# A change to a kernel

A Trainium2 kernel in raw Bass. Each change is traced through the code before it is run; then its result is given, and at the end why.

## The inputs

From the reference program:

~~~python
D_MODEL = 1024
BATCH = 1
SEQ = 2048
DEPTH = 1
MIX_WIDTH = D_MODEL
RET_WIDTH = MIX_WIDTH // 2
CONV_WIDTH = MIX_WIDTH - RET_WIDTH
RET_HEADS = 4
RET_HEAD_DIM = RET_WIDTH // RET_HEADS
CHUNK = 128
CONV_KERNEL = 31
MEM_LEN = 256
XATTN_HEADS = 4
XATTN_HEAD_DIM = D_MODEL // XATTN_HEADS
D_FF = 4 * D_MODEL
ROPE_THETA = 10000.0
EPS = 1e-6
IN_COLS = 4 * RET_WIDTH + 2 * CONV_WIDTH
kernel_name = "hybrid_retention_conformer_xattn_block"
_drawn_inputs = setup_inputs
def setup_inputs(seed: int = 0) -> dict:
    key = jax.random.key(seed)
    ks = jax.random.split(key, 24)
    f32 = jnp.float32
    def nrm(k, shape, scale):
        return jax.random.normal(k, shape, f32) * scale
    def gain(k, shape):
        return 1.0 + 0.05 * jax.random.normal(k, shape, f32)
    g0 = 1.0 - 2.0 ** (-5.0 - np.arange(RET_HEADS, dtype=np.float32))
    base_logit = jnp.asarray(np.log(g0) - np.log1p(-g0), f32)
    return {
        "x": jax.random.normal(ks[0], (BATCH, SEQ, D_MODEL), f32),
        "mem": jax.random.normal(ks[1], (BATCH, MEM_LEN, D_MODEL), f32),
        "positions": jnp.broadcast_to(jnp.arange(SEQ, dtype=jnp.int32), (BATCH, SEQ)),
        "mix_norm_w": gain(ks[2], (DEPTH, D_MODEL)),
        "w_in": nrm(ks[3], (DEPTH, D_MODEL, IN_COLS), D_MODEL ** -0.5),
        "ret_decay_f": base_logit[None] + 0.1 * jax.random.normal(ks[4], (DEPTH, RET_HEADS), f32),
        "ret_decay_b": base_logit[None] + 0.1 * jax.random.normal(ks[5], (DEPTH, RET_HEADS), f32),
        "ret_gn_w": gain(ks[6], (DEPTH, RET_WIDTH)),
        "ret_gn_b": nrm(ks[7], (DEPTH, RET_WIDTH), 0.02),
        "conv_w": nrm(ks[8], (DEPTH, CONV_KERNEL, 1, CONV_WIDTH), CONV_KERNEL ** -0.5),
        "conv_b": nrm(ks[9], (DEPTH, CONV_WIDTH), 0.02),
        "conv_ln_w": gain(ks[10], (DEPTH, CONV_WIDTH)),
        "conv_ln_b": nrm(ks[11], (DEPTH, CONV_WIDTH), 0.02),
        "w_out": nrm(ks[12], (DEPTH, MIX_WIDTH, D_MODEL), MIX_WIDTH ** -0.5),
        "xattn_norm_w": gain(ks[13], (DEPTH, D_MODEL)),
        "mem_norm_w": gain(ks[14], (DEPTH, D_MODEL)),
        "w_xq": nrm(ks[15], (DEPTH, D_MODEL, D_MODEL), D_MODEL ** -0.5),
        "w_xkv": nrm(ks[16], (DEPTH, D_MODEL, 2 * D_MODEL), D_MODEL ** -0.5),
        "w_xo": nrm(ks[17], (DEPTH, D_MODEL, D_MODEL), D_MODEL ** -0.5),
        "mlp_norm_w": gain(ks[18], (DEPTH, D_MODEL)),
        "w_ff1": nrm(ks[19], (DEPTH, D_MODEL, D_FF), D_MODEL ** -0.5),
        "w_ff2": nrm(ks[20], (DEPTH, D_FF, D_MODEL), D_FF ** -0.5),
        "final_norm_w": gain(ks[21], (D_MODEL,)),
    }
def setup_inputs(seed=0):
    import zlib
    import numpy as np
    out = dict(_drawn_inputs(seed))
    spreads = {}
    factors = {'ret_gn_w': 2.829,
     'ret_gn_b': 7.245,
     'conv_b': 3.812,
     'conv_ln_b': 6.903,
     'xattn_norm_w': 8.0,
     'mem_norm_w': 8.0,
     'mlp_norm_w': 6.601}
    for name, (base, spread) in spreads.items():
        noise = np.random.default_rng([zlib.crc32(name.encode()), seed]).standard_normal(out[name].shape)
        drawn = base * np.exp(spread * noise) if base else spread * noise
        out[name] = __import__('jax').numpy.asarray(drawn.astype(out[name].dtype))
    for name, factor in factors.items():
        out[name] = (out[name] * factor).astype(out[name].dtype)
    return out
~~~

## The kernel

This version passes the check below. Parts that the changes do not touch are left out, as marked.

~~~python
from contextlib import ExitStack
import numpy as np
import concourse.bass as bass
from concourse import mybir
F32 = mybir.dt.float32
F32R = mybir.dt.float32r
I32 = mybir.dt.int32
ALU = mybir.AluOpType
ACT = mybir.ActivationFunctionType
AX = mybir.AxisListType
P = 128
ROPE_THETA = 10000.0
EPS = 1e-6
MAGIC = 1.5 * 2.0 ** 23
TWO_PI_PARTS = (6.28125, 0.0019340515136718750, 1.2556440196931362e-06)
def build(nc, x, mem, positions, mix_norm_w, w_in, ret_decay_f, ret_decay_b, ret_gn_w, ret_gn_b,
          conv_w, conv_b, conv_ln_w, conv_ln_b, w_out, xattn_norm_w, mem_norm_w,
          w_xq, w_xkv, w_xo, mlp_norm_w, w_ff1, w_ff2, final_norm_w, rope_freq, out):
    S, D = x.shape[1], x.shape[2]
    M = mem.shape[1]
    KT = D // P
    NC = 512
    NS = S // NC
    HALF = S // 2
    NH = HALF // NC
    R = ret_gn_w.shape[1]
    CW = conv_b.shape[1]
    CT = CW // P
    TAPS = conv_w.shape[1]
    PAD = TAPS // 2
    HEADS = ret_decay_f.shape[1]
    HD = R // HEADS
    CH = S // P
    XH = 4
    XHD = D // XH
    FF = w_ff1.shape[2]
    FG = FF // D
    KSCALE = float(HD) ** -0.5
    XSCALE = float(XHD) ** -0.5
    assert HD == P and CT == HEADS == XH == NS == 4 and KT == 8 and NH == 2 and M == 2 * P and TAPS == 31
    G_MEM = NS * KT
    G_PROJ = G_MEM + KT
    PROJ = [("a", 16, 4), ("V", 0, 1), ("b", 20, 4), ("V", 1, 1), ("q", 0, 4), ("K", 0, 1),
            ("k", 4, 4), ("K", 1, 1), ("v", 8, 4), ("g", 12, 4)]
    GP = sum(b[2] for b in PROJ)
    BP = len(PROJ)
    CUM = [sum(b[2] for b in PROJ[:i]) for i in range(BP + 1)]
    G_HALF0 = G_PROJ + HEADS * GP
    G_XQ = NH * KT
    G_XO = G_XQ + XH * 8
    G_FF = G_XO + NH * KT
    G_PER_HALF = G_FF + FG * 2 * NH * KT
    J_HALF0 = HEADS * BP
    J_XQ, J_XO, J_FF = KT, 2 * KT, 3 * KT
    J_PER_HALF = J_FF + FG * 2 * KT
    N_PER_HALF = KT + FG * KT
    H_XQ, H_XO, H_FF = 16, 32, 48
    H_PER_HALF = H_FF + FG * 16
    Q_PER_HALF = 48
    xT_d = nc.dram_tensor("xT_d", [KT, P, NS, NC], F32).ap()
    proj_d = nc.dram_tensor("proj_d", [16, P, S], F32).ap()
    conv_d = nc.dram_tensor("conv_d", [CT, P, S], F32).ap()
    y_d = nc.dram_tensor("y_d", [KT, P, S], F32).ap()
    k_d = nc.dram_tensor("k_d", [KT, P, 2, M], F32).ap()
    v_d = nc.dram_tensor("v_d", [KT, P, 2, M], F32).ap()
    tab_d = nc.dram_tensor("tab_d", [2, P, S], F32).ap()
    es = ExitStack()
    with es:
        def sem(name):
            return es.enter_context(nc.semaphore(name))
        def alloc(stack, name, shape, dt):
            return stack.enter_context(nc.sbuf_tensor(name, shape, dt))
        ident = alloc(es, "ident", [P, P], F32)
        mean_mat = alloc(es, "mean_mat", [P, P], F32)
        sel = alloc(es, "sel", [P, P], F32)
        vec = alloc(es, "vec", [P, 60], F32)
        taps = alloc(es, "taps", [P, TAPS * CT], F32)
        cols = alloc(es, "cols", [P, 8], F32)
        eps, freq, half_pi, io_c = cols[:, 0:1], cols[:, 1:2], cols[:, 2:3], cols[:, 3:5]
        dec = alloc(es, "dec", [P, 2, HEADS], F32)
        lg = alloc(es, "lg", [P, 6, 2, HEADS], F32)
        zeta = alloc(es, "zeta", [P, 2, HEADS], F32)
        gch = alloc(es, "gch", [P, 2, HEADS], F32)
        junk = alloc(es, "junk", [P, 8], F32)
        mx, nb, sm, ri = (alloc(es, n, [P, 8], F32) for n in ("mx", "nb", "sm", "ri"))
        alloc(es, "to_4096", [P, 40], F32)
        wraw = alloc(es, "wraw", [P, 2, KT, P], F32)
        whi = alloc(es, "whi", [P, 2, KT, P], F32R)
        wlo = alloc(es, "wlo", [P, 2, KT, P], F32R)
        V_MIX, V_MEM, V_XN, V_MLP, V_FIN, V_CB, V_LNW, V_LNB, V_GNW, V_GNB = 0, 8, 16, 24, 32, 40, 44, 48, 52, 56
        ps = es.enter_context(nc.psum_tensor("ps", [P, 8, NC], F32))
        with ExitStack() as s1:
            xhi = alloc(s1, "xhi", [P, KT, NS, NC], F32R)
            xlo = alloc(s1, "xlo", [P, KT, NS, NC], F32R)
            rs = alloc(s1, "rs", [P, NS, NC], F32)
            rsm = alloc(s1, "rsm", [P, M], F32)
            mhi = alloc(s1, "mhi", [P, KT, M], F32R)
            mlo = alloc(s1, "mlo", [P, KT, M], F32R)
            with ExitStack() as s0:
                xt = alloc(s0, "xt", [P, 2, 4, D // 2], F32)
                memt = alloc(s0, "memt", [P, 2, D], F32)
                gap = alloc(s0, "gap", [P, NC + 2 * PAD], F32)
                xf = alloc(s0, "xf", [P, 4, NC], F32)
                sq0 = alloc(s0, "sq0", [P, 2, NC], F32)
                vrow, trow = xf[:, 0, 0:P], xf[:, 1, 0:P]
            kz = alloc(s1, "kz", [P, 4, M], F32)
            khl = alloc(s1, "khl", [P, 4, 2, M], F32R)
            ang = alloc(s1, "ang", [P, NC], F32)
            turns = alloc(s1, "turns", [P, NC], F32)
            pos_i = alloc(s1, "pos_i", [P, NC], I32)
            upad = alloc(s1, "upad", [P, S + 2 * PAD], F32)
            acc = alloc(s1, "acc", [P, S], F32)
            st = alloc(s1, "st", [P, NS, NC], F32)
        with ExitStack() as s2:
            def b2(name, shape=(P, S), dt=F32):
                return alloc(s2, name, list(shape), dt)
            qb_, qsb, vb, gb = (b2(n) for n in ("q_in", "q_sw", "v_in", "g_in"))
            q_rot_b, k_rot_b, q_f, q_b = (b2(n) for n in ("q_rot", "k_rot", "q_f", "q_b"))
            k_tok, v_tok, v_f, v_b = (b2(n, (P, CH, P)) for n in ("k_tok", "v_tok", "v_f", "v_b"))
            sT = b2("sT", (P, CH, P))
            io_t = sT[:, 0:3, :]
            y_b = b2("y_b", (P, NS, NC))
            st_f = b2("st_f", (P, CH, P))
            dmask = b2("dmask", (P, HEADS, P))
            xi_f, xi_b = b2("xi_f", (P, HEADS, P)), b2("xi_b", (P, HEADS, P))
            rec = b2("rec", (P, NC))
            st_b = b2("st_b", (P, CH, P))
            io_s = b2("io_s", (P, 2, P))
            cos_t, sin_t = b2("cos_t"), b2("sin_t")
            kb_, ksb = b2("k_in"), b2("k_sw")
            sg = b2("sg", (P, NS, NC))
            w1 = b2("w1", (P, 2, NC))
            cv = b2("cv", (P, CT, NC))
            cv_w = b2("cv_w", (P, 2, NC))
            cv_r = b2("cv_r", (P, NC))
        with ExitStack() as s3:
            def b3(name, shape, dt=F32, stack=s3):
                return alloc(stack, name, list(shape), dt)
            with ExitStack() as over:
                y_stage = b3("y_stage", (P, KT, NH, NC), F32, over)
            bhi, ahi, alo = (b3(n, (P, KT, NH, NC), F32R) for n in ("bhi", "ahi", "alo"))
            with ExitStack() as over:
                zfin = b3("zfin", (P, KT, NH, NC), F32, over)
            blo = b3("blo", (P, KT, NH, NC), F32R)
            res = b3("res", (P, KT, NH, NC))
            kh = b3("kh", (P, 2, 2, M), F32R)
            vh = b3("vh", (P, 2, 2, 2, P), F32R)
            with ExitStack() as over:
                rows = b3("rows", (P, 2, D), F32, over)
            pth, ptl = b3("pth", (P, 2, NC), F32R), b3("ptl", (P, 2, NC), F32R)
            rstd = b3("rstd", (P, NH, NC))
            sq = b3("sq", (P, 2, NC))
            ssq = b3("ssq", (P, NH, NC))
            z = b3("z", (P, 2, NC))
            pr = sq[:, :, :].rearrange("p u (t m) -> p u t m", t=2)
            Y_ORDER = [4, 5, 6, 7, 0, 1, 2, 3]
        phase = sem("phase")
        passed = sem("passed")
        consts = sem("consts")
        vec_in, vec_mm, vec_ok = sem("vec_in"), sem("vec_mm"), sem("vec_ok")
        w_full = [sem("w_full0"), sem("w_full1")]
        w_scaled = sem("w_scaled")
        w_hi = sem("w_hi")
        w_ready = sem("w_ready")
        mm_done = sem("mm_done")
        bank_free = sem("bank_free")
        x_in = [sem("x_in0"), sem("x_in1")]
        mem_in = sem("mem_in")
        hi0, sq0_done, ssq_done = sem("hi0"), sem("sq0_done"), sem("ssq_done")
        xf_done = sem("xf_done")
        xf_st = [sem(f"xf_st{n}") for n in range(4)]
        stat_mm, stat_sq, stat_rc = sem("stat_mm"), sem("stat_sq"), sem("stat_rc")
        sig_done, u_done, pad_ok = sem("sig_done"), sem("u_done"), sem("pad_ok")
        conv_step, acc_st = sem("conv_step"), sem("acc_st")
        st_st = [sem(f"st_st{n}") for n in range(NS)]
        kv_hi, kv_lo, vt_mm0 = sem("kv_hi"), sem("kv_lo"), sem("vt_mm0")
        kv_st = [sem(f"kv_st{n}") for n in range(4)]
        G0 = 4
        def released(eng, g):
            eng.wait_ge(bank_free, g + 1 + G0)
        def wait_alone(eng, which, value):
            eng.wait_ge(which, value)
            eng.sem_inc(passed, 1)
        def leave_phase(eng):
            eng.drain().then_inc(phase, 1)
        def end_phase(eng, n):
            leave_phase(eng)
            eng.wait_ge(phase, 5 * n)
        def start_at_one(eng, *semaphores):
            for which in semaphores:
                eng.sem_inc(which, 1)
        block = es.enter_context(nc.Block())
        l_q, l_qs, l_k, l_ks, l_v, l_g = (sem(n) for n in ("l_q", "l_qs", "l_k", "l_ks", "l_v", "l_g"))
        tab_in, tab, tab_sin, tab_st = (sem(n) for n in ("tab_in", "tab", "tab_sin", "tab_st"))
        dec_in, iot, dec_dve, dec_act = (sem(n) for n in ("dec_in", "iot", "dec_dve", "dec_act"))
        l_tab, dpos, dlin, zero_st = sem("l_tab"), sem("dpos"), sem("dlin"), sem("zero_st")
        p_qs, p_ks, p_qf = sem("p_qs"), sem("p_ks"), sem("p_qf")
        r_q, r_k, q_rot, k_rot = sem("r_q"), sem("r_k"), sem("q_rotd"), sem("k_rotd")
        kt_mm, vt_mm, kt_ev, vt_ev = sem("kt_mm"), sem("vt_mm"), sem("kt_ev"), sem("vt_ev")
        v2 = sem("v2")
        kvf_mm, kvb_mm, f_scan, b_scan = sem("kvf_mm"), sem("kvb_mm"), sem("f_scan"), sem("b_scan")
        s_mm, s_ev, y_mm, y_ev = sem("s_mm"), sem("s_ev"), sem("y_mm"), sem("y_ev")
        me_mm, cen, sqd, va_mm, std = sem("me_mm"), sem("cen"), sem("sqd"), sem("va_mm"), sem("std")
        rc, bc_mm, y_mul, y_aff, y_out = (sem(n) for n in ("rc", "bc_mm", "y_mul", "y_aff", "y_out"))
        sgd, gate, y_st = sem("sgd"), sem("gate"), sem("y_st")
        c_in, c_me, c_cen, c_sq, c_va, c_std, c_rc, c_mul, c_gat, c_sig, c_out, c_st = (
            sem(n) for n in ("c_in", "c_me", "c_cen", "c_sq", "c_va", "c_std", "c_rc", "c_mul", "c_gat", "c_sig", "c_out", "c_st"))
        y_in = [sem(f"y_in{k}") for k in range(KT)]
        r_in = [sem(f"r_in{k}") for k in range(KT)]
        ysp_hi, ysp_lo = sem("ysp_hi"), sem("ysp_lo")
        hi_done, lo_done, z_up = sem("hi_done"), sem("lo_done"), sem("z_up")
        sq_done, ss_zero, ss_done = sem("sq_done"), sem("ss_zero"), sem("ss_done")
        n_mm, n_sq, n_rc = sem("n_mm"), sem("n_sq"), sem("n_rc")
        kv_in = sem("kv_in")
        sc_mm, mx_done, nb_done, p_exp, ri_done, p_nrm = (sem(n) for n in ("sc_mm", "mx_done", "nb_done", "p_exp", "ri_done", "p_nrm"))
        pt_mm, pt_hi, pt_lo, o_hi = (sem(n) for n in ("pt_mm", "pt_hi", "pt_lo", "o_hi"))
        zf, f_tr, f_cp = sem("zf"), sem("f_tr"), sem("f_cp")
        f_st = [sem("f_st0"), sem("f_st1")]
        @block.sync
        def _(sp):
            start_at_one(sp, *xf_st)
            def load_weights(j, slot, src):
                sp.wait_ge(w_ready, j + 1)
                sp.dma_start(wraw[:, slot, :, :], src.rearrange("(k p) m -> p k m", p=P)).then_inc(w_full[slot], 16)
            xr = x.rearrange("b (n s p) d -> n p (b s) d", s=4, p=P)
            for s in range(2):
                sp.dma_start(xt[:, s, :, :], xr[0, :, :, s * (D // 2):(s + 1) * (D // 2)]).then_inc(x_in[s], 16)
            sp.wait_ge(x_in[0], 16)
            sp.dma_start(memt[:, :, :], mem.rearrange("b (s p) d -> p (b s) d", p=P)).then_inc(mem_in, 16)
            sp.dma_start(freq[:, :], rope_freq).then_inc(tab_in, 16)
            sp.dma_start(dec[:, 0, :], ret_decay_f[0:1, :].to_broadcast([P, HEADS])).then_inc(dec_in, 16)
            sp.dma_start(dec[:, 1, :], ret_decay_b[0:1, :].to_broadcast([P, HEADS])).then_inc(dec_in, 16)
            def proj_weights(c, b):
                kind, col, _ = PROJ[b]
                if kind == "K":
                    src = w_xkv[0, :, bass.ds((2 * c + col) * P, P)]
                elif kind == "V":
                    src = w_xkv[0, :, bass.ds((KT + 2 * c + col) * P, P)]
                else:
                    src = w_in[0, :, bass.ds((c + col) * P, P)]
                load_weights(BP * c + b, b % 2, src)
            proj_weights(0, 0)
            proj_weights(0, 1)
            with sp.Fori(0, NS) as n:
                for k in range(KT):
                    sp.wait_ge(xf_done, KT * n + k + 1)
                    sp.dma_start(xT_d[k, :, n, :], xf[:, k % 4, :]).then_inc(xf_st[k % 4], 16)
            for b in range(2, BP):
                proj_weights(0, b)
            with sp.Fori(1, HEADS) as c:
                for b in range(BP):
                    proj_weights(c, b)
            for s in range(4):
                sp.wait_ge(xf_st[s], 1 + 16 * NS * KT // 4)
            H2 = P // 2
            def load_k(h):
                sp.dma_start(kb_[:, :], proj_d[4 + h]).then_inc(l_k, 16)
                sp.dma_start(ksb[0:H2, :], proj_d[4 + h, H2:P]).then_inc(l_ks, 16)
                sp.dma_start(ksb[H2:P, :], proj_d[4 + h, 0:H2]).then_inc(l_ks, 16)
            def load_v(h):
                sp.dma_start(vb[:, :], proj_d[8 + h]).then_inc(l_v, 16)
            def load_q(h):
                sp.dma_start(qb_[:, :], proj_d[h]).then_inc(l_q, 16)
                sp.dma_start(qsb[0:H2, :], proj_d[h, H2:P]).then_inc(l_qs, 16)
                sp.dma_start(qsb[H2:P, :], proj_d[h, 0:H2]).then_inc(l_qs, 16)
            def load_g(h):
                sp.dma_start(gb[:, :], proj_d[12 + h]).then_inc(l_g, 16)
            def load_conv(n):
                sp.dma_start(cv[:, :, :], conv_chunk(conv_d, n)).then_inc(c_in, 16)
            def conv_chunk(d, n):
                return d[:, :, n * NC:(n + 1) * NC].rearrange("c p n -> p c n")
            sp.wait_ge(mm_done, G_PROJ + GP * (HEADS - 1) + CUM[8])
            sp.wait_ge(tab_st, 1 + 32 * HEADS)
            sp.dma_start(sin_t[:, :], tab_d[0]).then_inc(l_tab, 16)
            sp.dma_start(cos_t[:, :], tab_d[1]).then_inc(l_tab, 16)
            for n in range(4):
                sp.wait_ge(kv_st[n], 1 + 16 * HEADS)
            for n in range(NS):
                sp.wait_ge(st_st[n], 1 + 16 * 4)
            load_k(0)
            sp.wait_ge(mm_done, G_HALF0)
            load_v(0)
            load_q(0)
            load_g(0)
            for n in range(NS):
                sp.wait_ge(st_st[n], 1 + 16 * 4 * HEADS)
            sp.wait_ge(acc_st, 1 + 16 * HEADS)
            leave_phase(sp)
            sp.wait_ge(phase, 5 * 1)
            load_conv(0)
            for s in range(2):
                load_weights(J_HALF0 + s, s, w_out[0, :, s * P:(s + 1) * P])
            sp.wait_ge(k_rot, 1)
            load_k(1)
            sp.wait_ge(vt_mm, 4)
            load_v(1)
            sp.wait_ge(q_rot, 1)
            load_q(1)
            for h in range(HEADS):
                if h + 1 < HEADS:
                    sp.wait_ge(gate, 4 * (h + 1))
                    load_g(h + 1)
                if h + 2 < HEADS:
                    sp.wait_ge(k_rot, h + 2)
                    load_k(h + 2)
                    sp.wait_ge(vt_mm, 4 * (h + 2))
                    load_v(h + 2)
                    sp.wait_ge(q_rot, h + 2)
                    load_q(h + 2)
                if h + 1 == HEADS:
                    sp.wait_ge(q_rot, HEADS)
                    sp.wait_ge(vt_mm, 4 * HEADS)
                    sp.wait_ge(gate, 4 * HEADS)
                    sp.wait_ge(y_st, 16 * (HEADS - 1))
                    for k in Y_ORDER[:KT - 1]:
                        sp.dma_start(y_stage[:, k, :, :].rearrange("p a b -> p (a b)"), y_d[k, :, 0:HALF]).then_inc(y_in[k], 16)
                sp.wait_ge(y_out, 4 * (h + 1))
                n = NH if h + 1 == HEADS else 0
                sp.dma_start(y_d[h, :, n * NC:S], y_b[:, n:NS, :].rearrange("p a b -> p (a b)")).then_inc(y_st, 16)
                sp.wait_ge(c_out, CT * (h + 1))
                sp.dma_start(conv_chunk(y_d[HEADS:HEADS + CT], h), cv[:, :, :]).then_inc(c_st, 16)
                if h + 1 < HEADS:
                    sp.wait_ge(c_st, 16 * (h + 1))
                    load_conv(h + 1)
            sp.wait_ge(y_st, 16 * HEADS)
            sp.wait_ge(c_st, 16 * HEADS)
            leave_phase(sp)
            for h in range(2):
                J = J_HALF0 + J_PER_HALF * h
                with sp.Fori(1 - h, KT // 2) as i:
                    for s in range(2):
                        load_weights(J + 2 * i + s, s, w_out[0, :, bass.ds((2 * i + s) * P, P)])
                with sp.Fori(0, KT // 2) as i:
                    for s in range(2):
                        load_weights(J + J_XQ + 2 * i + s, s, w_xq[0, :, bass.ds((2 * i + s) * P, P)])
                with sp.Fori(0, KT // 2) as i:
                    for s in range(2):
                        load_weights(J + J_XO + 2 * i + s, s, w_xo[0, :, bass.ds((2 * i + s) * P, P)])
                with sp.Fori(0, FG) as g:
                    with sp.Fori(0, KT // 2) as i:
                        for s in range(2):
# ... lines 342 to 348 left out
        def _(pool):
# ... lines 350 to 375 left out
            def proj_split(c, b):
                first = isinstance(c, int) and b < 2
                used = G_PROJ + GP * c + (CUM[b - 1] if b >= 2 else CUM[BP - 1 + b] - GP)
                split_weights(BP * c + b, 16 * (5 * c + b // 2) + 16, b % 2, None if first else used,
                              V_MEM if PROJ[b][0] in "KV" else V_MIX, BP * c + b)
# ... lines 381 to 394 left out
            def swapped_k(h):
                pool.wait_ge(l_ks, 32 * h + 32)
                pool.tensor_tensor(ksb[:, :], ksb[:, :], sin_t[:, :], ALU.mult).then_inc(p_ks, 1)
            def swapped_q(h):
                pool.wait_ge(l_qs, 32 * h + 32)
                pool.tensor_tensor(qsb[:, :], qsb[:, :], sin_t[:, :], ALU.mult).then_inc(p_qs, 1)
            def decayed_q(h):
                pool.wait_ge(q_rot, h + 1)
                if not isinstance(h, int) or h:
                    pool.wait_ge(y_mm, 4 * h)
                for dst, xi in ((q_f, xi_f), (q_b, xi_b)):
                    pool.tensor_tensor(dst[:, :].rearrange("p (c q) -> p c q", q=P),
                                       q_rot_b[:, :].rearrange("p (c q) -> p c q", q=P),
                                       xi[:, bass.ds(h, 1), :].to_broadcast([P, CH, P]), ALU.mult).then_inc(p_qf, 1)
            def silu(h):
                for i in range(4):
                    pool.wait_ge(sgd, 4 * h + i + 1)
                    pool.tensor_tensor(sg[:, i, :], gb[:, i * NC:(i + 1) * NC], sg[:, i, :], ALU.mult).then_inc(gate, 1)
            def gated(h):
                for i in range(4):
                    pool.wait_ge(gate, 4 * h + i + 1)
                    pool.wait_ge(y_aff, 4 * h + i + 1)
                    dst = y_stage[:, HEADS - 1, i, :] if isinstance(h, int) and h == HEADS - 1 and i < NH else y_b[:, i, :]
                    pool.tensor_tensor(dst, y_b[:, i, :], sg[:, i, :], ALU.mult).then_inc(y_out, 1)
            def conv_silu(h):
                for c in range(CT):
                    pool.wait_ge(c_sig, CT * h + c + 1)
                    pool.tensor_tensor(cv[:, c, :], cv[:, c, :], (w1 if c < 2 else cv_w)[:, c % 2, :], ALU.mult).then_inc(c_out, 1)
# ... lines 423 to 459 left out
            for h in range(2):
                J = J_HALF0 + J_PER_HALF * h
                G = G_HALF0 + G_PER_HALF * h
                N = J_HALF0 + N_PER_HALF * h
                L = 16 * (J_HALF0 // 2) + 16 * (J_PER_HALF // 2) * h + 16
# ... lines 465 to 486 left out
        def _(pe):
# ... lines 488 to 501 left out
            def bank_ready(g):
                pe.wait_ge(bank_free, g + 1)
# ... lines 504 to 549 left out
            def key_tokens(h):
                pe.wait_ge(k_rot, h + 1)
                for i in range(4):
                    for c in range(4):
                        cc = 4 * i + c
                        last = pe.transpose(ps[:, 4 + i, c * P:(c + 1) * P], k_rot_b[:, cc * P:(cc + 1) * P], ident[:, :])
                    last.then_inc(kt_mm, 1)
            def value_tokens(h):
                pe.wait_ge(l_v, 16 * h + 16)
                for i in range(4):
                    pe.wait_ge(kt_ev, 4 * h + i + 1)
                    for c in range(4):
                        cc = 4 * i + c
                        last = pe.transpose(ps[:, 4 + i, c * P:(c + 1) * P], vb[:, cc * P:(cc + 1) * P], ident[:, :])
                    last.then_inc(vt_mm, 1)
# ... lines 565 to 604 left out
            def norms(h):
                pe.wait_ge(c_in, 16 * h + 16)
                pe.wait_ge(cen, 4 * h + 4)
                for c in range(CT):
                    last = pe.matmul(ps[:, 1, :], mean_mat[:, :], cv[:, c, :], start=(c == 0), stop=(c == CT - 1))
                last.then_inc(c_me, 1)
                for i in range(4):
                    pe.wait_ge(sqd, 4 * h + i + 1)
                    pe.matmul(ps[32 * i:32 * i + 32, 0, :], mean_mat[:, 0:32], w1[:, i % 2, :], start=True, stop=True).then_inc(va_mm, 1)
                for c in range(CT):
                    pe.wait_ge(c_sq, CT * h + c + 1)
                    pe.matmul(ps[:, 2, :], mean_mat[:, :], cv_w[:, c % 2, :], start=(c == 0), stop=(c == CT - 1)).then_inc(c_va, 1)
            def spread(h):
                pe.wait_ge(rc, h + 1)
                for i in range(4):
                    pe.matmul(ps[:, 4 + i, :], sel[32 * i:32 * i + 32, :], rec[32 * i:32 * i + 32, :], start=True, stop=True).then_inc(bc_mm, 1)
# ... lines 621 to 633 left out
            def stats(h, count, first):
                pe.wait_ge(ss_done, 2 + count)
                if first is not None:
                    first()
                for n in range(NH):
                    pe.matmul(ps[:, 4 + n, :], mean_mat[:, :], ssq[:, n, :], start=True, stop=True).then_inc(n_mm, 1)
            for h in range(2):
                G = G_HALF0 + G_PER_HALF * h
                J = J_HALF0 + J_PER_HALF * h
                H = H_PER_HALF * h
                def product(i, g, j, hi, lo, ready, order=range(KT)):
                    for s in range(2):
                        for n in range(NH):
                            bank_ready(g + 4 * i + 2 * s + n)
                            gemm(2 * s + n, s, lambda k: hi[:, k, n, :], lambda k: lo[:, k, n, :], NC,
                                 ready if s == 0 and n == 0 else None, order, j + 2 * i + s if n == 0 else None)
                def mix(i, h=h, ready=None):
                    product(i, G_HALF0 + G_PER_HALF * h, J_HALF0 + J_PER_HALF * h, ahi, alo, ready, Y_ORDER)
                def split_done(k, h=h):
                    pe.wait_ge(ysp_lo, KT * h + Y_ORDER.index(k) + 1)
# ... lines 654 to 658 left out
                with pe.Fori(0, XH) as hh:
                    for r in range(2):
                        for n in range(NH):
                            bank_ready(G + G_XQ + 8 * hh + 2 * r + n)
                            gemm(2 * r + n, r, lambda k: bhi[:, k, n, :], lambda k: blo[:, k, n, :], NC,
                                 (lambda k: pe.wait_ge(lo_done, H + 2 * k + 2)) if r == n == 0 else None,
                                 block=J + J_XQ + 2 * hh + r if n == 0 else None)
                    U = 16 * h + 4 * hh
                    pe.wait_ge(kv_in, 128 * h + 32 * hh + 32)
                    def scores(u):
# ... lines 669 to 671 left out
                        for t in range(2):
                            o = ps[:, 4 + u % 2, t * M:(t + 1) * M]
                            tt = 2 * (u % 2) + t
                            for r in range(2):
                                a, b = (q[:, 6 + r, n, tt * P:(tt + 1) * P] for q in (ahi, alo))
                                pe.matmul(o, a, kh[:, r, 0, :], start=(r == 0), stop=False)
                                pe.matmul(o, a, kh[:, r, 1, :], start=False, stop=False)
                                last = pe.matmul(o, b, kh[:, r, 0, :], start=False, stop=(r == 1))
                        last.then_inc(sc_mm, 1)
                    def turn_probs(u):
                        pe.wait_ge(p_nrm, 2 * U + 2 * u + 2)
                        pe.wait_ge(pt_lo, U + u + 1)
                        for m in range(2):
                            for t in range(2):
                                last = pe.transpose(ps[:, 6 + u % 2, (2 * m + t) * P:(2 * m + t + 1) * P],
                                                    pr[:, u % 2, t, m * P:(m + 1) * P], ident[:, :])
                        last.then_inc(pt_mm, 1)
                    def outputs(n):
                        pe.wait_ge(pt_lo, U + 2 * n + 4)
                        for d in range(2):
                            bank_ready(G + G_XQ + 8 * hh + 4 + 2 * n + d)
                            o = ps[:, 2 * n + d, :]
                            for m in range(2):
                                pe.matmul(o, vh[:, d, 0, m, :], pth[:, m, :], start=(m == 0), stop=False)
                                pe.matmul(o, vh[:, d, 0, m, :], ptl[:, m, :], start=False, stop=False)
                                last = pe.matmul(o, vh[:, d, 1, m, :], pth[:, m, :], start=False, stop=(m == 1))
                            last.then_inc(mm_done, 1)
# ... lines 699 to 709 left out
                with pe.Fori(0, KT // 2) as i:
                    product(i, G + G_XO, J + J_XO, ahi, alo, lambda k: released(pe, G + G_XQ + 8 * (k // 2) + 6 + k % 2))
                stats(h, Q_PER_HALF * h + 32, lambda: pe.wait_ge(p_exp, 32 * h + 32 + 4))
                with pe.Fori(0, FG) as g:
                    with pe.Fori(0, KT // 2) as i:
                        product(i, G + G_FF + 32 * g, J + J_FF + 16 * g, bhi, blo,
                                lambda k: pe.wait_ge(lo_done, H + H_XO + 2 * k + 2))
                    with pe.Fori(0, KT // 2) as i:
                        product(i, G + G_FF + 32 * g + 16, J + J_FF + 16 * g + KT, ahi, alo,
                                lambda k: pe.wait_ge(lo_done, H + H_FF + 16 * g + 2 * k + 2))
                stats(h, Q_PER_HALF * h + 48, lambda: pe.wait_ge(n_sq, 6 * h + 4))
# ... lines 721 to 735 left out
        def _(act):
# ... lines 737 to 773 left out
            with act.Fori(0, HEADS) as c:
                G = G_PROJ + GP * c
                def last_of(b):
                    released(act, G + CUM[b + 1] - 1)
                def store_proj(b, tile):
                    for n in range(NS):
                        released(act, G + CUM[b] + n)
                        act.dma_start(proj_d[tile + c, :, n * NC:(n + 1) * NC], st[:, n, :]).then_inc(st_st[n], 16)
                def high(b, slot):
                    act.wait_ge(kv_st[slot], 1 + 16 * c)
                    if slot < 2:
                        act.wait_ge(vt_mm0, 2 * c + slot + 1)
                        act.activation(khl[:, slot, 0, :], ps[:, 6 + slot, 0:M], ACT.Copy).then_inc(kv_hi, 1)
                    else:
                        last_of(b)
                        act.activation(khl[:, slot, 0, :], kz[:, slot, :], ACT.Copy).then_inc(kv_hi, 1)
                def store_kv(slot, order):
                    act.wait_ge(kv_lo, 1 + 4 * c + order + 1)
                    dst = (v_d if slot < 2 else k_d)[2 * c + slot % 2]
                    act.dma_start(dst, khl[:, slot, :, :].bitcast(F32)).then_inc(kv_st[slot], 16)
# ... lines 794 to 826 left out
            def key_evac(h):
                act.wait_ge(kvb_mm, 4 * h)
                for i in range(4):
                    act.wait_ge(kt_mm, 4 * h + i + 1)
                    act.activation(k_tok[:, 4 * i:4 * i + 4, :].rearrange("p c d -> p (c d)"), ps[:, 4 + i, :], ACT.Copy).then_inc(kt_ev, 1)
            def value_evac(h):
                act.wait_ge(y_mm, 4 * h)
                for i in range(4):
                    act.wait_ge(vt_mm, 4 * h + i + 1)
                    act.activation(v_tok[:, 4 * i:4 * i + 4, :].rearrange("p c d -> p (c d)"), ps[:, 4 + i, :], ACT.Copy).then_inc(vt_ev, 1)
            def weighted_values(h):
                act.wait_ge(vt_ev, 4 * h + 4)
                if not isinstance(h, int) or h:
                    wait_alone(act, kvb_mm, 4 * h)
                act.activation(v_f[:, :, :], v_tok[:, :, :], ACT.Copy, scale=zeta[:, 0, bass.ds(h, 1)]).then_inc(v2, 1)
                act.activation(v_b[:, :, :], v_tok[:, :, :], ACT.Copy, scale=zeta[:, 1, bass.ds(h, 1)]).then_inc(v2, 1)
            def affine(h):
                for i in range(4):
                    wait_alone(act, y_mul, 1 + 4 * h + i + 1)
                    act.activation(y_b[:, i, :], y_b[:, i, :], ACT.Identity, bias=vec[:, bass.ds(V_GNB + h, 1)],
                                   scale=vec[:, bass.ds(V_GNW + h, 1)]).then_inc(y_aff, 1)
            def gates(h):
                act.wait_ge(l_g, 16 * h + 16)
                act.wait_ge(y_out, 4 * h)
                for i in range(4):
                    act.activation(sg[:, i, :], gb[:, i * NC:(i + 1) * NC], ACT.Sigmoid).then_inc(sgd, 1)
                act.wait_ge(y_st, 16 * h)
                for i in range(4):
                    act.wait_ge(y_mm, 4 * h + i + 1)
                    act.activation(y_b[:, i, :], ps[:, 4 + i, :], ACT.Copy).then_inc(y_ev, 1)
# ... lines 857 to 874 left out
            def conv_gates(h):
                for c in range(CT):
                    w, b = vec[:, V_LNW + c:V_LNW + c + 1], vec[:, V_LNB + c:V_LNB + c + 1]
                    act.wait_ge(c_mul, CT * h + c + 1)
                    act.activation((w1 if c < 2 else cv_w)[:, c % 2, :], cv[:, c, :], ACT.Sigmoid, bias=b, scale=w).then_inc(c_gat, 1)
                for c in range(CT):
                    w, b = vec[:, V_LNW + c:V_LNW + c + 1], vec[:, V_LNB + c:V_LNB + c + 1]
                    act.wait_ge(c_gat, CT * h + c + 1)
                    act.activation(cv[:, c, :], cv[:, c, :], ACT.Identity, bias=b, scale=w).then_inc(c_sig, 1)
# ... lines 884 to 911 left out
            def split_high(h, tiles):
                for k in tiles:
                    if k != HEADS - 1:
                        act.wait_ge(y_in[k], 16 * h + 16)
                    elif h == 0:
                        act.wait_ge(y_out, 4 * (HEADS - 1) + NH)
                    else:
                        act.wait_ge(y_in[k], 16)
                    act.activation(ahi[:, k, :, :], y_stage[:, k, :, :], ACT.Copy).then_inc(ysp_hi, 1)
            def load_residual(k, h):
                act.dma_start(res[:, k, :, :], xT_d[k, :, bass.ds(2 * h, 2), :]).then_inc(r_in[k], 16)
# ... lines 923 to 929 left out
            for h in range(2):
                G = G_HALF0 + G_PER_HALF * h
                H = H_PER_HALF * h
                Q = Q_PER_HALF * h
                def residual(i, u, hb, qb):
                    for s in range(2):
                        for n in range(NH):
                            e = 4 * i + 2 * s + n
                            released(act, u + 4 * i + 2 * s + n)
                            act.activation(bhi[:, 2 * i + s, n, :], res[:, 2 * i + s, n, :], ACT.Copy).then_inc(hi_done, 1)
                            wait_alone(act, ss_done, qb + e + 1)
                            act.activation(sq[:, n, :], res[:, 2 * i + s, n, :], ACT.Square).then_inc(sq_done, 1)
                def norm_sqrt(count):
                    for n in range(NH):
                        act.wait_ge(n_mm, 6 * h + count + n + 1)
                        act.activation(rstd[:, n, :], ps[:, 4 + n, :], ACT.Sqrt, bias=eps[:, :], scale=P / D).then_inc(n_sq, 1)
# ... lines 946 to 948 left out
                with act.Fori(0, XH) as hh:
                    U = 16 * h + 4 * hh
# ... lines 951 to 954 left out
                    for r in range(2):
                        for n in range(NH):
                            e = 4 * hh + 2 * r + n
                            released(act, G + G_XQ + 8 * hh + 2 * r + n)
                            act.activation(ahi[:, 6 + r, n, :], z[:, n, :], ACT.Copy).then_inc(hi_done, 1)
                    def o_high(n):
                        for d in range(2):
                            act.wait_ge(mm_done, G + G_XQ + 8 * hh + 4 + 2 * n + d + 1)
                            act.activation(ahi[:, 2 * hh + d, n, :], ps[:, 2 * n + d, :], ACT.Copy).then_inc(o_hi, 1)
                    def exponents(u):
                        act.wait_ge(nb_done, U + u + 1)
                        for t in range(2):
                            c = 2 * u + t
                            act.activation(pr[:, u % 2, t, :], ps[:, 4 + u % 2, t * M:(t + 1) * M], ACT.Exp, bias=nb[:, c:c + 1],
                                           scale=XSCALE, accum_out=sm[:, c:c + 1]).then_inc(p_exp, 1)
                    def probs_high(u):
                        act.wait_ge(pt_mm, U + u + 1)
                        act.activation(pth[:, :, (u % 2) * M:(u % 2 + 1) * M],
                                       ps[:, 6 + u % 2, :].rearrange("p (m k) -> p m k", m=2), ACT.Copy).then_inc(pt_hi, 1)
# ... lines 974 to 989 left out
                def hidden_high(g):
                    with act.Fori(0, KT // 2) as i:
                        for s in range(2):
                            for n in range(NH):
                                e = 4 * i + 2 * s + n
                                act.wait_ge(z_up, 64 * h + 16 * g + e + 1)
                                act.activation(ahi[:, 2 * i + s, n, :], z[:, n, :], ACT.Copy).then_inc(hi_done, 1)
                with act.Fori(0, FG - 1) as g:
                    hidden_high(g)
# ... lines 999 to 1034 left out
        def _(dve):
# ... lines 1036 to 1039 left out
            def step(ins, n):
                ins.then_inc(dec_dve, 1)
                dve.wait_ge(dec_dve, n)
# ... lines 1043 to 1080 left out
            with dve.Fori(0, HEADS) as c:
                G = G_PROJ + GP * c
                def evac(b, n, dst):
                    g = CUM[b] + n
                    dve.wait_ge(mm_done, G + g + 1)
                    dve.tensor_tensor(dst, ps[:, g % 4, :], rs[:, n, :], ALU.mult).then_inc(bank_free, 1)
                def evac_kv(b, slot):
                    g = CUM[b]
                    dve.wait_ge(mm_done, G + g + 1)
                    dve.tensor_tensor(kz[:, slot, :], ps[:, g % 4, 0:M], rsm[:, :], ALU.mult).then_inc(bank_free, 1)
                def low(slot, order):
                    dve.wait_ge(kv_hi, 4 * c + order + 1)
                    src = ps[:, 6 + slot, 0:M] if slot < 2 else kz[:, slot, :]
                    dve.tensor_tensor(khl[:, slot, 1, :], src, khl[:, slot, 0, :], ALU.subtract).then_inc(kv_lo, 1)
# ... lines 1095 to 1111 left out
                def turn(m, ins):
                    ins.then_inc(tab, 1)
                    dve.wait_ge(tab, 9 * c + m + 1)
# ... lines 1115 to 1155 left out
            def decay_masks():
                dve.wait_ge(iot, 5)
                dve.tensor_scalar(io_t[:, 1, :], io_t[:, 0, :], 0.0, None, ALU.max).then_inc(dpos, 1)
                dve.wait_ge(dpos, 1)
                step(dve.tensor_scalar(io_t[:, 2, :], io_t[:, 0, :], 0.0, -1.0, ALU.min, ALU.mult), 10)
                for h in range(HEADS):
                    dve.tensor_scalar(dmask[:, h, :], io_t[:, 1, :], lg[:, 5, 0, h:h + 1], None, ALU.mult).then_inc(dlin, 1)
                    dve.wait_ge(dlin, h + 1)
                    step(dve.scalar_tensor_tensor(out=dmask[:, h, :], in0=io_t[:, 2, :], scalar=lg[:, 5, 1, h:h + 1],
                                                  in1=dmask[:, h, :], op0=ALU.mult, op1=ALU.add), 11 + h)
                dve.wait_ge(dec_act, 2 + 4 * HEADS + 1)
                step(dve.tensor_scalar(zeta[:, :, :], zeta[:, :, :], KSCALE, None, ALU.mult), 11 + HEADS)
            def rotate_k(h):
                dve.wait_ge(l_k, 16 * h + 16)
                dve.tensor_tensor(kb_[:, :], kb_[:, :], cos_t[:, :], ALU.mult).then_inc(r_k, 1)
                dve.wait_ge(r_k, h + 1)
                dve.wait_ge(p_ks, h + 1)
                dve.tensor_tensor(k_rot_b[:, :], kb_[:, :], ksb[:, :], ALU.add).then_inc(k_rot, 1)
            def rotate_q(h):
                dve.wait_ge(l_q, 16 * h + 16)
                dve.tensor_tensor(qb_[:, :], qb_[:, :], cos_t[:, :], ALU.mult).then_inc(r_q, 1)
                dve.wait_ge(r_q, h + 1)
                dve.wait_ge(p_qs, h + 1)
                dve.tensor_tensor(q_rot_b[:, :], qb_[:, :], qsb[:, :], ALU.add).then_inc(q_rot, 1)
# ... lines 1180 to 1196 left out
            def masked_scores(h):
                for i in range(4):
                    dve.wait_ge(s_mm, 4 * h + i + 1)
                    dve.tensor_tensor(sT[:, 4 * i:4 * i + 4, :], ps[:, i, :].rearrange("p (c q) -> p c q", c=4),
                                      dmask[:, h, :].unsqueeze(1).to_broadcast([P, 4, P]), ALU.mult).then_inc(s_ev, 1)
# ... lines 1202 to 1214 left out
            def conv_norm(h):
                dve.wait_ge(c_std, 1 + h + 1)
                dve.reciprocal(cv_r[:, :], cv_r[:, :]).then_inc(c_rc, 1)
                dve.wait_ge(c_rc, h + 1)
                for c in range(CT):
                    dve.tensor_tensor(cv[:, c, :], cv[:, c, :], cv_r[:, :], ALU.mult).then_inc(c_mul, 1)
            def split_low(h, tiles):
                for k in tiles:
                    dve.wait_ge(ysp_hi, KT * h + Y_ORDER.index(k) + 1)
                    dve.tensor_tensor(alo[:, k, :, :], y_stage[:, k, :, :], ahi[:, k, :, :], ALU.subtract).then_inc(ysp_lo, 1)
            dve.wait_ge(l_tab, 32)
            rotate_k(0)
# ... lines 1227 to 1233 left out
            def next_rotation(h):
                dve.wait_ge(s_mm, 4 * h + 4)
                dve.wait_ge(p_qf, 2 * h + 2)
                rotate_k(h + 1)
                rotate_q(h + 1)
# ... lines 1239 to 1259 left out
            for h in range(2):
                G = G_HALF0 + G_PER_HALF * h
                H = H_PER_HALF * h
                Q = Q_PER_HALF * h
                def residual(i, g, hb, qb):
                    for s in range(2):
                        for n in range(NH):
                            e = 4 * i + 2 * s + n
                            m = 2 * i + s
                            dve.wait_ge(mm_done, g + e + 1)
                            dve.tensor_tensor(res[:, m, n, :], ps[:, 2 * s + n, :], res[:, m, n, :], ALU.add).then_inc(bank_free, 1)
                            dve.wait_ge(hi_done, hb + e + 1)
                            dve.tensor_tensor(blo[:, m, n, :], res[:, m, n, :], bhi[:, m, n, :], ALU.subtract).then_inc(lo_done, 1)
                            dve.wait_ge(sq_done, qb + e + 1)
                            dve.wait_ge(ss_done, qb + e + 1)
                            dve.tensor_tensor(ssq[:, n, :], ssq[:, n, :], sq[:, n, :], ALU.add).then_inc(ss_done, 1)
                def norm_recip(count):
                    for n in range(NH):
                        dve.wait_ge(n_sq, 6 * h + count + n + 1)
                        dve.reciprocal(rstd[:, n, :], rstd[:, n, :]).then_inc(n_rc, 1)
                    dve.wait_ge(n_rc, 6 * h + count + 2)
                def zero_sums(count, h=h):
                    dve.memset(ssq[:, :, :], 0.0).then_inc(ss_zero, 1)
                    wait_alone(dve, ss_zero, 3 * h + count + 1)
                def first_sums(h):
                    zero_sums(0, h)
                    for k in range(KT):
                        wait_alone(dve, r_in[k], 16 * h + 16)
# ... lines 1288 to 1293 left out
                with dve.Fori(0, XH) as hh:
                    U = 16 * h + 4 * hh
                    for r in range(2):
                        for n in range(NH):
# ... lines 1298 to 1300 left out
                            dve.wait_ge(hi_done, H + H_XQ + 4 * hh + e + 1)
                            dve.tensor_tensor(alo[:, 6 + r, n, :], z[:, n, :], ahi[:, 6 + r, n, :], ALU.subtract).then_inc(lo_done, 1)
                    def row_max(u):
                        c = slice(2 * u, 2 * u + 2)
                        dve.wait_ge(sc_mm, U + u + 1)
                        dve.tensor_reduce(mx[:, c], ps[:, 4 + u % 2, :].rearrange("p (t m) -> p t m", t=2), AX.X, ALU.max).then_inc(mx_done, 1)
                        dve.wait_ge(mx_done, U + u + 1)
                        dve.tensor_scalar(nb[:, c], mx[:, c], -XSCALE, None, ALU.mult).then_inc(nb_done, 1)
                    def normalise(u):
                        dve.wait_ge(p_exp, 2 * U + 2 * u + 6)
                        dve.reciprocal(ri[:, 2 * u:2 * u + 2], sm[:, 2 * u:2 * u + 2]).then_inc(ri_done, 1)
                        dve.wait_ge(ri_done, U + u + 1)
                        for t in range(2):
                            dve.tensor_scalar(pr[:, u % 2, t, :], pr[:, u % 2, t, :], ri[:, 2 * u + t:2 * u + t + 1], None,
                                              ALU.mult).then_inc(p_nrm, 1)
                    def probs_low(u):
                        cols = slice((u % 2) * M, (u % 2 + 1) * M)
                        dve.wait_ge(pt_hi, U + u + 1)
                        dve.tensor_tensor(ptl[:, :, cols], ps[:, 6 + u % 2, :].rearrange("p (m k) -> p m k", m=2),
                                          pth[:, :, cols], ALU.subtract).then_inc(pt_lo, 1)
                    def o_low(n):
                        for d in range(2):
                            dve.wait_ge(o_hi, 16 * h + 4 * hh + 2 * n + d + 1)
                            dve.tensor_tensor(alo[:, 2 * hh + d, n, :], ps[:, 2 * n + d, :], ahi[:, 2 * hh + d, n, :],
                                              ALU.subtract).then_inc(bank_free, 1)
                    row_max(0)
# ... lines 1327 to 1343 left out
                def hidden(g):
                    with dve.Fori(0, KT // 2) as i:
                        for s in range(2):
                            for n in range(NH):
# ... lines 1348 to 1354 left out
                                dve.wait_ge(hi_done, H + H_FF + 16 * g + e + 1)
                                dve.tensor_tensor(alo[:, 2 * i + s, n, :], z[:, n, :], ahi[:, 2 * i + s, n, :],
                                                  ALU.subtract).then_inc(lo_done, 1)
                def add_hidden(g, squares):
# ... lines 1359 to 1377 left out
                def final_norm(k, n):
                    dve.scalar_tensor_tensor(out=zfin[:, k, n, :], in0=res[:, k, n, :], scalar=vec[:, V_FIN + k:V_FIN + k + 1],
                                             in1=rstd[:, n, :], op0=ALU.mult, op1=ALU.mult).then_inc(zf, 1)
# ... lines 1381 to 1396 left out
_INS = ['x', 'mem', 'positions', 'mix_norm_w', 'w_in', 'ret_decay_f', 'ret_decay_b', 'ret_gn_w', 'ret_gn_b',
        'conv_w', 'conv_b', 'conv_ln_w', 'conv_ln_b', 'w_out', 'xattn_norm_w', 'mem_norm_w',
        'w_xq', 'w_xkv', 'w_xo', 'mlp_norm_w', 'w_ff1', 'w_ff2', 'final_norm_w']
def kernel(**inputs):
# ... lines 1401 to 1404 left out
    for name in _INS:
        a = np.ascontiguousarray(inputs[name])
        arrays[f"in_{name}"] = a
        args.append(nc.dram_tensor(f"in_{name}", a.shape, mybir.dt.from_np(a.dtype), kind="ExternalInput").ap())
# ... lines 1409 to 1411 left out
    args.append(nc.dram_tensor("rope_freq", (2 * half, 1), F32, kind="ExternalInput").ap())
    out = nc.dram_tensor("out", (1, 2048, 1024), F32, kind="ExternalOutput").ap()
# ... lines 1414 to 1417 left out
~~~

## The check

Each version is built for the chip and then run in the instruction-level simulator with its race detector on. The run must end, and the outputs must be finite and agree with the reference within bounds. A version can fail by a data race, a semaphore race, a deadlock, NaN or inf, wrong values, a read of memory that it has not written, or a refusal by the build. The simulator fills memory that was never written with NaN and refuses most reads of bytes that still belong to an earlier tile. The race detector takes semaphore waits and drains, with what follows from them, as order. Queue order serves between TensorE's matmuls and transposes, except in the row-tile case below; on another engine it does not order a compute instruction's write after an earlier compute instruction's read, whatever the distance. It also counts as data races, when nothing orders them, two engines on one PSUM bank and 32-partition quadrant, reads included; two matmuls from different row tiles of one tiling mode into one bank and quadrant; and two Pool instructions in which different Q7 cores both read or both write the same 16 partitions, the cores being counted from each operand's start partition. A wait on an engine's compute instruction covers its earlier compute instructions. Most reads of SBUF or PSUM bytes last written under another tensor's name are refused, padding included.

## Change 1, to the kernel above

~~~diff
--- before.py
+++ after.py
@@ -83,14 +83,20 @@
         gch = alloc(es, "gch", [P, 2, HEADS], F32)
         junk = alloc(es, "junk", [P, 8], F32)
         mx, nb, sm, ri = (alloc(es, n, [P, 8], F32) for n in ("mx", "nb", "sm", "ri"))
-        alloc(es, "to_4096", [P, 40], F32)
+        LINE = 16
+        def skip(stack, name, lines):
+            alloc(stack, name, [P, lines * LINE], F32)
         wraw = alloc(es, "wraw", [P, 2, KT, P], F32)
+        alloc(es, "to_512", [P, 40], F32)
         whi = alloc(es, "whi", [P, 2, KT, P], F32R)
+        skip(es, "before_wlo", 1)
         wlo = alloc(es, "wlo", [P, 2, KT, P], F32R)
         V_MIX, V_MEM, V_XN, V_MLP, V_FIN, V_CB, V_LNW, V_LNB, V_GNW, V_GNB = 0, 8, 16, 24, 32, 40, 44, 48, 52, 56
         ps = es.enter_context(nc.psum_tensor("ps", [P, 8, NC], F32))
         with ExitStack() as s1:
+            skip(s1, "before_xhi", 5)
             xhi = alloc(s1, "xhi", [P, KT, NS, NC], F32R)
+            skip(s1, "before_xlo", 1)
             xlo = alloc(s1, "xlo", [P, KT, NS, NC], F32R)
             rs = alloc(s1, "rs", [P, NS, NC], F32)
             rsm = alloc(s1, "rsm", [P, M], F32)
@@ -114,6 +120,7 @@
         with ExitStack() as s2:
             def b2(name, shape=(P, S), dt=F32):
                 return alloc(s2, name, list(shape), dt)
+            skip(s2, "before_q", 6)
             qb_, qsb, vb, gb = (b2(n) for n in ("q_in", "q_sw", "v_in", "g_in"))
             q_rot_b, k_rot_b, q_f, q_b = (b2(n) for n in ("q_rot", "k_rot", "q_f", "q_b"))
             k_tok, v_tok, v_f, v_b = (b2(n, (P, CH, P)) for n in ("k_tok", "v_tok", "v_f", "v_b"))
@@ -138,7 +145,12 @@
                 return alloc(stack, name, list(shape), dt)
             with ExitStack() as over:
                 y_stage = b3("y_stage", (P, KT, NH, NC), F32, over)
-            bhi, ahi, alo = (b3(n, (P, KT, NH, NC), F32R) for n in ("bhi", "ahi", "alo"))
+            bhi = b3("bhi", (P, KT, NH, NC), F32R)
+            skip(s3, "before_ahi", 3)
+            ahi = b3("ahi", (P, KT, NH, NC), F32R)
+            skip(s3, "before_alo", 1)
+            alo = b3("alo", (P, KT, NH, NC), F32R)
+            skip(s3, "before_blo", 5)
             with ExitStack() as over:
                 zfin = b3("zfin", (P, KT, NH, NC), F32, over)
             blo = b3("blo", (P, KT, NH, NC), F32R)
~~~

### Trace

1. The hunks, in order.
 - Hunk 1: the 160-byte pad `to_4096` goes. `LINE` and `skip` appear. A 160-byte pad `to_512` goes after `wraw`, and 64 bytes before `wlo`. In `s1`, 320 bytes go before `xhi` and 64 before `xlo`.
 - Hunk 2: in `s2`, 384 bytes go before `q_in`.
 - Hunk 3: in `s3`, `bhi`, `ahi`, `alo` are allocated one by one, with 192 bytes before `ahi`, 64 before `alo`, 320 before `blo`/`zfin`.
 - No instruction, semaphore, PSUM bank or index changes. Only SBUF addresses move.

2. Legality. A line is 16 F32 = 64 bytes, so every moved start stays a multiple of 4. The Trainium skill's SBUF page asks only for a multiple of the element size. `skip` calls `alloc`, defined above it; every pad name is new and distinct, and no instruction touches a pad. Pads sit in the same stacks as their neighbours, so release order is intact.

3. Space. Common part before: 512·3 + 240 + 496 + 32 + 32 + 192 + 32·3 + 128 + 160 = 2912, plus 3·8192 = 27488. After: 27552.
 Phase 1 after: 320 + 65536 + 64 + 65536 + 8192 + 1024 + 8192 + 8192 = 157056 up to `kz`, then 4096 + 8192 + 3·2048 + 8312 + 8192 + 8192 = 43128, so 200184.
 Total 227736 bytes, against 227288 before and 229376 in 224 KiB. The passing total already exceeds 208 KiB, so this build does not keep the 16 KiB scratch within that limit.
 Could a hidden base eat the remaining 1640? The old name `to_4096` suggests `wraw` at 4096, a base of up to 1184; that gives 228920, 456 below the limit, or about 448 with the rounding of `upad`. It fits, though the base itself is inferred.

4. The phases reuse addresses, so offsets from the end E of the common part decide. `s1` after: `xhi` [320, 65856), `xlo` [65920, 131456), `rs` to 139648, `rsm` to 140672, `mhi` to 148864, `mlo` to 157056, `kz` to 161152, `khl` to 169344, `ang` to 171392, `turns` to 173440, `pos_i` to 175488, `upad` to 183800, `acc` to 191992, `st` to 200184.
 `s2` after: `q_in` 384, `q_sw` 8576, `v_in` 16768, `g_in` 24960, `q_rot` 33152, `k_rot`, `q_f`, `q_b` to 65920; `k_tok`..`v_b` to 98688; `sT` 106880, `y_b` 115072, `st_f` 123264, `dmask` 125312, `xi` pair 129408, `rec` 131456, `st_b` 139648, `io_s` 140672, `cos_t` 148864, `sin_t` 157056, `k_in` 165248, `k_sw` 173440, `sg` 181632, `w1` 185728, `cv` 193920, `cv_w` 198016, `cv_r` 200064.

5. Early loads across phase 1 to 2. The sync queue loads `sin_t` and `cos_t` while `xhi`/`xlo` still feed matmuls, after `sp.wait_ge(mm_done, G_PROJ + GP * (HEADS - 1) + CUM[8])`. Do the tables now touch `rs` or `xlo`? `cos_t` is exactly `mhi`, `sin_t` exactly `mlo`: 320 + 64 in `s1` equals 384 in `s2`. CUM[8] lies after the last "K" block, so `mhi`/`mlo` are finished.
 `load_k(0)` fills [157056, 173440), exactly `kz`, `khl`, `ang`, `turns`, the same set as before, behind the `kv_st` and `tab_st` waits. `load_v(0)`, `load_q(0)`, `load_g(0)` fill [384, 33152), wholly inside `xhi`, after `sp.wait_ge(mm_done, G_HALF0)`. `k_tok` still starts at `xlo`, `rec` ends where it ends, and `st_b` and `io_s` coincide with `rs` and `rsm`. No early target reaches a new owner.

6. `y_stage` [0, 32768), loaded during head 3. Tiles are 4096 bytes. Tile 0 now covers the pad and `q_in`; tile 2 [8192, 12288) straddles `q_in`/`q_sw`; tile 4 [16384, 20480) straddles `q_sw`/`v_in`; tile 6 [24576, 28672) straddles `v_in`/`g_in`. Is any tile sent after only part of the waits? All seven loads follow `q_rot` 4, `vt_mm` 16 and `gate` 16. `q_rot` covers `q_in`, `q_sw` and Pool's `p_qs`; `vt_mm` covers `v_in`; `gate` covers `g_in` and, through `sgd`, ACT's reads. Tile 3, written by `gated`, is [12288, 16384), still inside `q_sw` alone, so its protection does not alter.

7. `ahi` is at 32768 + 192 = 32960, up to 65728; `alo` at 65792, up to 98560. New overlaps: `ahi` tile 0 with the last 192 bytes of `g_in`, and `alo` tile 0 with the last 128 bytes of `q_b`.
 For the first, `split_high` waits `y_in[0]`, whose DMA was issued after `gate` 16, so both readers of `g_in` are finished. The Trainium skill's DMA page says the full increment means the data has landed.
 For the second, PE reads `q_b` for the y product. ACT passes `act.wait_ge(y_mm, 4 * h + i + 1)` to evacuate y, and `split_low` waits `ysp_hi` after it. Head 3's y also had to be evacuated before `y_out` and hence tile 3. Even for the early tiles the ACT program orders its split after those waits, unless the omitted call sites place it earlier; the call sites did not change. In `Y_ORDER`, tile 0 comes fifth, and its ordering is no weaker than that of `ahi` tile 4 over `q_f`.

8. `blo` at 98560 + 320 = 98880, up to 131648. Tile 7 gains 192 bytes of `st_b`. `blo` is written by `residual` in phase 3, on results of `w_out` matmuls consuming the whole split y, long after `st_b`'s last use. `zfin` starts at the same 98880 because the pad precedes both, and has the same size. `y_stage` and `bhi` both start at E. `rows` still starts with `pth`.

9. `res` at 131648, up to 164416. Tile 0 [131648, 135744) lies in `st_b` only, as before, and misses `rec`, which ends at 131456. Tile 1 [135744, 139840) gains 192 bytes of `io_s`; it used to end at `st_b`'s end. Which reads could still be open there? `io_s` is decay setup, feeding `xi_f`/`xi_b`, which Pool reads for head 0 before the first y. Tile 1 can be loaded only after head 3's use of `st_b`, which depends on it. Tile 2 over `io_s` and `cos_t`, 3 over `cos_t`, 4 over `cos_t`/`sin_t`, 5 over `sin_t`, 6 over `sin_t`/`k_in`, 7 over `k_in`: the old sets. The calls of `load_residual` are left out, so this rests on head 0's setup preceding head 3.

10. The rest of `s3`: `kh` [164416, 168512) over `k_in`/`k_sw`; `vh` to 172608 over `k_sw`; `pth` to 176704 over `k_sw`/`sg`; `ptl` to 180800 over `sg`; `rstd` to 184896 over `sg`/`w1`; `sq` to 188992 over `w1`/`cv`; `ssq` to 193088 over `cv`; `z` to 197184 over `cv`/`cv_w`. With the old offsets (`s2` 384 lower, `s3` 576 lower) each pair is the same, so no wait is asked to cover another buffer.

11. Within phase 1, `xt`, `memt`, `gap`, `xf`, `sq0` and the later `kz`..`st` all shift by the same 384, so their mutual overlaps are unchanged. `wraw`, `whi`, `wlo` overlap nothing.

12. Weighing. No certain fault emerges. The riskiest new access is `res` tile 1 over the head of `io_s`, closed by the setup chain ahead of head 0's `decayed_q`; next is `alo` tile 0 over `q_b`, closed by ACT's `y_mm` wait. Space should hold with about 450 bytes or more free. The forecast is that the version passes.

Verdict before the run: it passes the check (chance of passing: 90 in 100).

### Result

The version passed the check. It also gave the right result on a Trainium2 chip.

## Why change 1 passed

A near version failed with a data race:

~~~text
RaceCondition: Single-core race (core 0)
READ(rsm) without proper synchronization with prior op WRITE(cos_t) that updates l_tab to 32, but this READ only waited on l_tab >= 0. The prior op is SDMA packets on HWDGE queue of SP (qSPDynamicHW) engines 0,1,2,3,4,5,6,7,8,9,10,11,12,13,14,15 (#79 on engine 0).
Prior Instruction I-270 :  SP DMACopy out=[dt.float32@cos_t_set:[[2048, 128], [1, 2048]]] in=[dt.float32@tab_d_set+262144:[[2048, 128], [1, 2048]]] queue=qSPDynamicHW mode=Copy oob_is_err=True cce_op=AluOpType.bypass single_packet=False ant_dge_precooked=True  update:S[l_tab]+=16
[cut]
~~~

From that version to this one:

~~~diff
--- before.py
+++ after.py
@@ -121,4 +121,5 @@
             def b2(name, shape=(P, S), dt=F32):
                 return alloc(s2, name, list(shape), dt)
+            skip(s2, "before_q", 6)
             qb_, qsb, vb, gb = (b2(n) for n in ("q_in", "q_sw", "v_in", "g_in"))
             q_rot_b, k_rot_b, q_f, q_b = (b2(n) for n in ("q_rot", "k_rot", "q_f", "q_b"))
~~~

The change moves only SBUF addresses, so it holds if early writes of the next phase still land on buffers whose readers are finished. The tightest place is the table load. After `sp.wait_ge(mm_done, G_PROJ + GP * (HEADS - 1) + CUM[8])` and `sp.wait_ge(tab_st, 1 + 32 * HEADS)`, the sync queue fills `sin_t` and `cos_t` while phase 1 is still running.

Counted from the end of the common part, the pads before `xhi` and `xlo` (320 + 64 = 384 bytes) put `rsm` at [139648, 140672) and `mhi` at [140672, 148864). `skip(s2, "before_q", 6)` adds the same 384, so `cos_t` is exactly `mhi` and `sin_t` exactly `mlo`. Those feed the memory matmuls, which the `mm_done` wait covers.

Without that line `cos_t` is [140288, 148480) and takes the last 384 bytes of `rsm`. `evac_kv` reads `rsm` on DVE. For the last "K" block it waits for the same `mm_done` value as the sync queue, since CUM[7] + 1 = CUM[8] = 20. Nothing in the printed waits orders that read before the load. The message names exactly READ(`rsm`) against WRITE(`cos_t`). The rule, from the check, is that an unordered read and write of the same bytes race.

The trace in hindsight. The forecast was right. Step 5 decided it: its address match for `cos_t` and `sin_t` is what the near run confirms. It did not mention `evac_kv`, the `rsm` reader that a shift would expose.

Step 7 is false in "New overlaps: `ahi` tile 0 with the last 192 bytes of `g_in`, and `alo` tile 0 with the last 128 bytes of `q_b`". By its own offsets, `ahi` tiles 2, 4 and 6 also gain the last 192 bytes of `q_rot`, `k_rot` and `q_f`. `alo` tiles 2, 4 and 6 gain the last 128 bytes of `k_tok`, `v_tok` and `v_f`.

The inferred base in step 3, the unseen split calls in step 7 and the left-out `load_residual` calls in step 9 were open. The pass settles that the space fits and that no race was detected.

To carry over. When pads shift buffers that a later phase reuses by address, recompute the overlap of each load issued before the phase ends, and check that its wait covers readers on every engine, not only the matmuls.
